# A change to a kernel

A Trainium2 kernel in raw Bass. Each change is traced through the code before it is run; then its result is given, and at the end why.

## The inputs

From the reference program:

~~~python
D_MODEL = 1024
BATCH = 1
SEQ = 512
DEPTH = 1
EPS = 1e-6
GLA_HEADS = 4
GLA_DK = 48
GLA_DV = 96
GLA_GATE_RANK = 16
GLA_GATE_NORM = 16.0
GLA_CHUNK = 64
DSA_HEADS = 6
DSA_DH = 64
IDX_HEADS = 4
IDX_DIM = 32
TOPK_MAX = 256
QUERY_BLOCK = 128
POOL_GROUPS = 4
POOL_GC = 64
POOL_WINDOWS = (2, 4, 8, 16)
REL_BUCKETS = 32
REL_MAX_DIST = 128
GLA_W = GLA_HEADS * GLA_DV
DSA_W = DSA_HEADS * DSA_DH
POOL_W = POOL_GROUPS * POOL_GC
D_MIX = GLA_W + DSA_W + POOL_W
IN_SIZES = (
    GLA_HEADS * GLA_DK,
    GLA_HEADS * GLA_DK,
    GLA_W,
    GLA_GATE_RANK,
    GLA_W,
    DSA_W,
    DSA_W,
    DSA_W,
    DSA_W,
    IDX_HEADS * IDX_DIM,
    IDX_DIM,
    IDX_HEADS,
    POOL_W,
    POOL_W,
)
IN_COLS = sum(IN_SIZES)
CHUNK = 64
D_CONV = D_MODEL
CONV_WIDTH = 31
D_SGU = D_MODEL
SGU_BLOCK = 128
SGU_GROUPS = 8
SGU_GROUP_DIM = D_SGU // SGU_GROUPS
D_IN = 2 * D_CONV + 2 * D_SGU + 2 * D_MODEL
N_EXPERTS = 32
TOP_K = 4
D_EXPERT = D_MODEL
SWIGLU_LIMIT = 7.0
SSD_CONV = 5
def setup_inputs(seed=0):
    out = dict(first_inputs(seed))
    for name, value in second_inputs(seed + 1).items():
        if name != "x":
            out[name + "_2"] = value
    for name, value in third_inputs(seed + 2).items():
        if name != "x":
            out[name + "_3"] = value
    return out
def setup_inputs(seed=0):
    import zlib
    import numpy as np
    out = dict(_drawn_inputs(seed))
    spreads = {}
    factors = {'rel_bias': 3.653,
     'b_in_2': 8.0,
     'conv_b_2': 6.629,
     'ln_a_g_2': 4.221,
     'ln_a_b_2': 8.0,
     'b_a_2': 6.771,
     'ln_v_g_2': 6.066,
     'ln_v_b_2': 8.0,
     'b_s_2': 2.95,
     'b_b_2': 7.835,
     'b_out_2': 2.959,
     'b_router_2': 4.763,
     'b_gu_2': 8.0,
     'b_dn_2': 7.074,
     'norm_mlp_w_3': 7.411,
     'd_skip_3': 64.0,
     'hg_norm_w_3': 21.168,
     'dt_bias_3': 3.712,
     'a_log_3': 3.621,
     'ssd_norm_w_3': 7.639}
    for name, (base, spread) in spreads.items():
        noise = np.random.default_rng([zlib.crc32(name.encode()), seed]).standard_normal(out[name].shape)
        drawn = base * np.exp(spread * noise) if base else spread * noise
        out[name] = __import__('jax').numpy.asarray(drawn.astype(out[name].dtype))
    for name, factor in factors.items():
        out[name] = (out[name] * factor).astype(out[name].dtype)
    return out
~~~

## The kernel

This version passes the check below. Parts that the changes do not touch are left out, as marked.

~~~python
import math
from contextlib import ExitStack
import numpy as np
import concourse.bass as bass
from concourse import mybir
ACT = mybir.ActivationFunctionType
ALU = mybir.AluOpType
AX = mybir.AxisListType.X
F32 = mybir.dt.float32
U32 = mybir.dt.uint32
P = 128
T = 512
D = 1024
KT = D // P
# ... lines 15 to 17 left out
GLA_H, GLA_DK, GLA_DV, GLA_RANK, GLA_CHUNK = 4, 48, 96, 16, 64
DSA_H, DSA_DH, IDX_H, IDX_DIM = 6, 64, 4, 32
# ... lines 20 to 25 left out
HALF = 512
# ... lines 27 to 33 left out
def constant_parts():
    i = np.arange(P)
    row, col = i[:, None], i[None, :]
# ... lines 37 to 62 left out
    at, where = 0, {}
# ... lines 64 to 78 left out
        self.bank = [ctx.enter_context(nc.psum_tensor(f"bank{i}", [P, 512], F32)) for i in range(8)]
        self.stage_n = 0
    def columns(self, name):
        at, n = column_places()[0][name]
        return self.table[:, at:at + n]
    def const(self, name, rows=P):
        at, n = self.where[name]
        return self.consts[0:rows, at:at + n]
def clear_used(nc, used):
# ... lines 88 to 91 left out
            n += 1
        nc.gpsimd.sem_clear(range(used[0], used[0] + n))
        del used[:n]
# ... lines 95 to 101 stand in the diff
    ctx.callback(USED.extend, [s.num for s in out])
    return out
def bufs(nc, ctx, prefix, **shapes):
    out = []
    for name, shape in shapes.items():
        out.append(ctx.enter_context(nc.sbuf_tensor(f"{prefix}_{name}", list(shape), F32)))
    return out
def columns(vector, n=P):
    return vector.rearrange("(t p) -> p t", p=n)
class Stream:
    def __init__(self, core, ctx, name, slots, pieces, side=None, first=None):
# ... lines 113 to 150 left out
class SevenProducts:
    HT = T // 2
    def __init__(self, core, ctx, stream, name, units, places, values, eager=(0,), whole=()):
# ... lines 154 to 156 left out
        self.count = 4 * len(units)
# ... lines 158 to 184 left out
    def split(self, n):
        return sum(m not in self.whole for m in range(n))
    def wait_product(self, engine, n, p):
        at = self.order(n).index(p)
# ... lines 189 to 251 left out
        at = self.split(n)
# ... lines 253 to 297 left out
        at = self.split(n)
# ... lines 299 to 303 left out
        tt = self.nc.vector.tensor_tensor
        (a11, a12), (a21, a22) = self.quadrants(self.weights_of(dve, n), n)
        s1, s2, s3, s4 = (self.S[:, n % 2, i] for i in range(4))
        at = self.split(n)
# ... lines 308 to 316 left out
        tt, at = self.nc.vector.tensor_tensor, 4 * self.sums_of[u]
# ... lines 318 to 339 left out
        tt, part = self.nc.vector.tensor_tensor, self.half_sum[:, n % 2, :]
        other = self.units[n // 4]["into"](2 * n + 1)
        at = self.split(n)
# ... lines 343 to 352 left out
        tt, part = self.nc.vector.tensor_tensor, self.half_sum[:, n % 2, :]
# ... lines 354 to 362 left out
def seven_products(core, ctx, stream, name, units, values, normed=(), places=None):
# ... lines 364 to 428 left out
        self.nc, self.parts, self.ones, self.places, self.bank = nc, parts, ones, places, bank
        self.count = sum(w.shape[1] // HALF for _, w, _ in parts)
# ... lines 431 to 473 left out
    def copy(self, act):
        act.wait_ge(self.turned, self.count)
        at = 0
        for _, w, out in self.parts:
            n = w.shape[1] // P
            self.nc.scalar.copy(out[:, 0:n], self.bank[:, at:at + n]).then_inc(self.copied, 1)
            at += n
def bcast_rows(row, n=P):
# ... lines 482 to 489 left out
    at, where = 0, {}
# ... lines 491 to 504 left out
        loaded, vectors_zeroed, vectors_loaded, turned, copied, ones_set, columns_turned, small = sems(
            nc, ctx, *(f"lx_{s}" for s in ("loaded", "vectors_zeroed", "vectors_loaded", "turned", "copied", "ones",
                                           "columns_turned", "small")))
        block = ctx.enter_context(nc.Block())
        parts = []
        for name, (at, n) in where.items():
# ... lines 511 to 592 left out
    def __init__(self, core, ctx, name, src, dst, ones, scratch, gain, bias=None, centre=False, func=None, eps=EPS,
                 ready=None, rstd=None, banks=(0, 1)):
        nc = core.nc
        self.core, self.src, self.dst, self.ones, self.gain, self.bias = core, src, dst, ones, gain, bias
# ... lines 597 to 620 left out
        nc, ones = self.core.nc, self.ones
# ... lines 622 to 630 left out
        nc, ones = self.core.nc, self.ones
# ... lines 632 to 713 left out
        self.nc, self.x, self.dst, self.ones, self.gain = nc, x, dst, ones, gain
# ... lines 715 to 744 left out
        vec = self.nc.vector
# ... lines 746 to 756 left out
        vec.scalar_tensor_tensor(out=self.rstd[:], in0=self.spread_ps[:], scalar=1.0 / D, in1=self.rstd[:], op0=ALU.mult,
                                 op1=ALU.add).then_inc(self.varied, 1)
# ... lines 759 to 763 left out
        vec = self.nc.vector
# ... lines 765 to 785 left out
        func(self.first, self.first, ACT.Exp, scale=-0.5).then_inc(self.first_inverted, 1)
# ... lines 787 to 824 left out
    B = core.bank
# ... lines 826 to 842 left out
        hidden, wh, wrow, top = bufs(nc, ctx, "sel", hidden=[P, P], wh=[P, TT, IDX_H], wrow=[IDX_H, T], top=[P, 8])
# ... lines 844 to 954 left out
            def after(instruction):
                dve.wait_ge(step, steps.by(instruction))
# ... lines 957 to 1000 left out
    B = core.bank
    CH = T // GLA_CHUNK
    C = GLA_CHUNK
    gq, gk, gv, gz, gate = (to[n] for n in ("gq", "gk", "gv", "gz", "ggate"))
# ... lines 1005 to 1011 left out
        loaded, zeroed, pe_done, act_done, dve_done, chained = sems(
            nc, ctx, "gla_loaded", "gla_zeroed", "gla_product", "gla_scalar", "gla_vector", "gla_state")
# ... lines 1014 to 1154 left out
def dsa_attend(core, to, ident, spare, bias, flip, windows, pick, y, pool_mix):
    nc = core.nc
    B = core.bank
    dq, dk, dv, gate = (to[n] for n in ("dq", "dk", "dv", "dgate"))
    units = [(t, h) for t in range(TT) for h in range(DSA_H)]
    N = len(units)
    with ExitStack() as ctx:
        R = 3
# ... lines 1163 to 1227 left out
            def after(instruction):
                dve.wait_ge(step, steps.by(instruction))
# ... lines 1230 to 1279 left out
class PoolMix:
    def __init__(self, core, ctx, to, pool_w, pool_scale, y):
        nc = core.nc
        self.core, self.u, self.gate, self.y = core, to["pu"], to["pgate"], y
# ... lines 1284 to 1287 left out
        self.loaded, self.step, self.pooled, self.mixed, self.scaled = sems(
            nc, ctx, "pool_loaded", "pool_step", "pool_pooled", "pool_mixed", "pool_scaled")
# ... lines 1290 to 1295 left out
    def sums(self, dve):
# ... lines 1297 to 1299 left out
        def after(instruction):
            dve.wait_ge(self.step, steps.by(instruction))
# ... lines 1302 to 1306 left out
        for k, window in enumerate(WINDOWS):
            tile, row = k // 2, 64 * (k % 2)
# ... lines 1309 to 1335 left out
def mix_out(core, xT, y_gla, y_dsa, y_pool):
    nc = core.nc
    B = core.bank
    parts = [(y_gla, h, GLA_DV) for h in range(4)] + [(y_dsa, k, P) for k in range(3)] + [(y_pool, k, P) for k in range(2)]
    with ExitStack() as ctx:
# ... lines 1341 to 1348 left out
        def _(pe):
            pieces = [stream.take(pe) for _ in range(3)]
            weights = [(w, j) for w in pieces for j in range(w.shape[1])]
# ... lines 1352 to 1390 left out
ALPHA = 2.0 ** 0.25
N_EXPERTS, TOP_K, D_EXPERT = 32, 4, 1024
SWIGLU_LIMIT, SWIGLU_ALPHA = 7.0, 1.702
# ... lines 1394 to 1399 stand in the diff
    B = core.bank
    evict = [evict] * passes if isinstance(evict, tuple) else evict
    with ExitStack() as ctx:
        copied = dict(zip(("scalar", "vector"), sems(nc, ctx, f"{name}_by_scalar", f"{name}_by_vector")))
# ... lines 1404 to 1455 left out
        biased, done = sems(nc, ctx, f"{name}_biased", f"{name}_done")
# ... lines 1457 to 1466 left out
    B = core.bank
# ... lines 1468 to 1471 left out
    bank = lambda n: B[n % 8 if n < SIX else (n - SIX) % 6]
# ... lines 1473 to 1599 left out
    B = core.bank
# ... lines 1601 to 1603 left out
        loaded = core.gating_loaded
# ... lines 1605 to 1691 left out
        (sums,) = bufs(nc, ctx, "ao", sums=[P, 4, T])
# ... lines 1693 to 1701 left out
    B = core.bank
# ... lines 1703 to 1751 left out
def second_block(core, a, xT, hT, ident, ones, early_ctx):
    nc = core.nc
    c = second_columns(core)
    mod = core.mod2
    finish_modulation(core, "mod2", mod, c["b_mod"])
# ... lines 1757 to 1763 stand in the diff
    NE = N_EXPERTS
    SH = [P, TT, NE]
    wr, br, number, upto, part = gate
# ... lines 1767 to 1777 stand in the diff
                                              "chosen", "counted", "expert_known", "listed", "steps_known",
                                              "first_known", "first_picked", "first_out")))
        xb1, xb2 = first_operands(hT)
# ... lines 1781 to 1783 left out
        nth, pos, _, inside, _ = place_tables(hT)
# ... lines 1785 to 1857 left out
        def _(dve):
# ... lines 1859 to 1861 left out
            def after(instruction):
                dve.wait_ge(step, steps.by(instruction))
            tt, wide = nc.vector.tensor_tensor, lambda ap, shape: ap.to_broadcast(shape)
# ... lines 1865 to 1909 left out
            after(nc.vector.tensor_scalar(split[:], n_big[:], float(P), None, ALU.mult))
            after(tt(beyond, met[:, :, 1:2], split[:, 1:2].unsqueeze(1).to_broadcast([P, TT, 1]), ALU.subtract))
            for t in range(TT):
# ... lines 1913 to 1918 stand in the diff
            after(tt(more[:], upto_small[:, NE - 1:NE], upto_big[:, NE - 1:NE], ALU.subtract))
            after(nc.vector.tensor_scalar(passed[:], upto_small[:], 2.0, -2.0, ALU.mult, ALU.add))
            after(tt(passed[:], passed[:], wide(more[:], [P, NE]), ALU.is_le))
            after(tt(passed[:], passed[:], n_small[:], ALU.mult))
            after(nc.vector.memset(passed[:, 0:2], 0.0))
# ... lines 1924 to 1951 stand in the diff
    xb2 = spare[:, 5:7, :].rearrange("p a (k c) -> p (a k) c", c=P)
    return xb1, xb2
def place_tables(spare):
# ... lines 1955 to 1961 stand in the diff
    C = SMALL
    gu, dn, gu_v, dn_v, gu_loaded, dn_loaded = weights
    parts = (slice(0, C), slice(C, 2 * C))
    big_v = rows_dram[0:SMALL_AT + 2 * P, :].rearrange("(b c) d -> b c d", c=P)
# ... lines 1966 to 1972 stand in the diff
        htm = dn[:, 1].rearrange("p (t d) -> p t d", t=TT)
        first_hidT2 = spare[:, 5:7, :].rearrange("p a t -> p (a t)")
        placed = 16 * TT * TOP_K
        hidT1, hidT2, yb1, yb2 = rows1.rearrange("p (j h c) -> p j h c", h=2, c=C), rows2, hid1, hid2
        gu_used = [sems(nc, ctx, *(f"moe_gu_used{x}{q}" for q in range(4))) for x in range(2)]
# ... lines 1978 to 1994 stand in the diff
        def _(sp):
            def load_gu(x, i, quarters=range(4)):
                e = expert_of(sp, x, i + 1)
                for q in quarters:
                    sp.wait_ge(gu_used[x][q], i + 1)
                    sp.dma_start(gu[:, 4 * x + q], gu_v[bass.ds(e, 1), :, 2 * q:2 * q + 2, :].rearrange(
                        "a p k n -> (a p) k n")).then_inc(gu_loaded[x][q], 16)
            def load_dn(x, i, used, parts=range(2)):
                e = expert_of(sp, x, i)
                for c in parts:
                    if used is not None:
                        sp.wait_ge(dn_used[c], used)
                    sp.dma_start(dn[:, c].rearrange("p (k n) -> p k n", n=D), dn_v[
                        bass.ds(e, 1), :, 4 * c:4 * c + 4, :].rearrange("a p k n -> (a p) k n")).then_inc(dn_loaded[c], 16)
# ... lines 2009 to 2015 left out
            last = last_of(sp)
            with sp.Fori(1, last) as i:
                load_gu(0, i)
# ... lines 2019 to 2026 stand in the diff
                pool.wait_ge(rows_known, TT * (j + 1))
                for t in range(TT):
# ... lines 2029 to 2032 left out
        def _(pe):
# ... lines 2034 to 2038 left out
            def turn_rows2(i):
                pe.wait_ge(rows2_loaded, 16 * i)
                turn(rows2, (5, 6), rows2_turned)
            def turn_rows1(i):
                pe.wait_ge(rows1_loaded, 32 * i)
                turn(rows1, (7,), rows1_turned)
            def turn_hid2(i, first):
                pe.wait_ge(hid2_made, 2 * i + 2)
# ... lines 2047 to 2055 stand in the diff
                    pe.wait_ge(xb2_made, 2 * i)
                    pe.wait_ge(read_out, 3 * i)
                for q in range(4):
                    pe.wait_ge(gu_loaded[0][q], 16 * i + 16)
                    for n in range(4):
                        if q == 0 and n == 2 and not first:
                            pe.wait_ge(yb2_made, 2 * i)
                        k = 2 * q + n % 2
                        kk = n % 2
                        for bank, col in (((0, 0), (1, E)), ((2, HALF), (3, E + HALF)))[n // 2]:
                            mm = nc.tensor.matmul(B[bank][:], xb2[:, k, :], gu[:, q, kk, col:col + HALF],
                                                  start=(k == 0), stop=False)
                    if q < 3:
                        mm.then_inc(gu_used[0][q], 1)
                pe.wait_ge(bias2_loaded, 16 * i + 16)
                for r, bank in enumerate((0, 2, 1, 3)):
                    mm = nc.tensor.matmul(B[bank][:], ones[32 * r:32 * r + 1, :], bias[0][32 * r:32 * r + 1, :], start=False,
                                          stop=True)
                mm.then_inc(gu_used[0][3], 1)
            def gate_up1(i, first):
                if not first:
                    pe.wait_ge(xb1_made, i)
                pe.wait_ge(read_out, 3 * i + 1)
                for q in range(4):
                    pe.wait_ge(gu_loaded[1][q], 16 * i + 16)
                    for kk in range(2):
                        k = 2 * q + kk
                        for bank, col in ((0, 0), (1, E)):
                            for h, part in enumerate(parts):
                                mm = nc.tensor.matmul(B[bank][part, :], xb1[:, k % 4, k // 4, :],
                                                      gu[:, 4 + q, kk, col + h * HALF:col + (h + 1) * HALF],
                                                      start=(k == 0), stop=False, skip_group_check=True)
                    if q < 3:
                        mm.then_inc(gu_used[1][q], 1)
                pe.wait_ge(bias1_loaded, 16 * i + 16)
                for r in range(4):
                    mm = nc.tensor.matmul(B[r // 2][parts[r % 2], :], ones[32 * r:32 * r + 1, 0:C],
                                          bias[1][32 * r:32 * r + 1, :], start=False, stop=True, skip_group_check=True)
                mm.then_inc(gu_used[1][3], 1)
            def down2(i, first):
                left = first_hidT2 if first else hidT2
                pe.wait_ge(read_out, 3 * i + 2)
                for c in range(2):
                    pe.wait_ge(dn_loaded[c], 32 * i + 16)
                    pe.wait_ge(hidT2_made, 2 * i + 1 + c)
                    for j in range(4):
                        k = 4 * c + j
                        for n in range(2):
                            mm = nc.tensor.matmul(B[2 + n][:], left[:, k * P:(k + 1) * P],
# ... lines 2105 to 2120 stand in the diff
            def second_half(i, first):
                gate_up1(i, first)
                turn_hid2(i, first)
# ... lines 2124 to 2127 left out
            def step_units(i, first):
                gate_up2(i, False)
                turn_hid1(i)
# ... lines 2131 to 2144 stand in the diff
                act.dma_start(rows2[:], big_v[bass.ds(i, 1), :, :].rearrange("a c n -> (a c) n")).then_inc(
                    rows2_loaded, 16)
            def load_rows1(i):
                for h, part in enumerate(parts):
                    act.dma_start(rows1[part, :], small_v[bass.ds(i, 1), :, h * HALF:(h + 1) * HALF].rearrange(
                        "a c n -> (a c) n")).then_inc(rows1_loaded, 16)
# ... lines 2151 to 2164 left out
            def sigmoid(count, into):
                act.wait_ge(clipped, count)
                nc.scalar.activation(into, g, ACT.Sigmoid, scale=SWIGLU_ALPHA).then_inc(sig_made, 1)
            def hidden2_out(i, first):
                act.wait_ge(hid2_turned, i + 1)
                for c in range(2):
                    nc.scalar.copy((first_hidT2 if first else hidT2)[:, c * HALF:(c + 1) * HALF], B[5 + c][:]).then_inc(hidT2_made, 1)
            def hidden1_out(done):
                act.wait_ge(hid1_turned, done)
                nc.scalar.copy(rows1, B[7][:]).then_inc(hidT1_made, 1)
            def results2_out(i):
                act.wait_ge(dn_used[1], 2 * i + 1)
                for n in range(2):
                    nc.scalar.copy(yb2[:, n * HALF:(n + 1) * HALF], B[2 + n][:]).then_inc(yb2_made, 1)
                act.wait_ge(yb2_made, 2 * i + 2)
                act.dma_start(big_v[bass.ds(i, 1), :, :].rearrange("a c n -> (a c) n"), yb2[:]).then_inc(stored2, 16)
            def results1_out(done):
                act.wait_ge(dn_used[1], 2 * done)
                nc.scalar.copy(yb1, B[4][:]).then_inc(yb1_made, 1)
                act.wait_ge(yb1_made, done)
                for h, part in enumerate(parts):
                    act.dma_start(small_v[bass.ds(done - 1, 1), :, h * HALF:(h + 1) * HALF].rearrange(
                        "a c n -> (a c) n"), yb1[part, :]).then_inc(stored1, 16)
            def step_units(i, first):
# ... lines 2189 to 2206 left out
                act.wait_ge(gu_used[1][3], i + 1)
                load_bias1(e1)
                if first:
                    rows2_out(i + 1)
                results2_out(i)
                load_rows2(i + 2)
# ... lines 2213 to 2231 stand in the diff
            vec = nc.vector
            STEPS = 6
            def hidden(i, third, gate, up, used, hid, made, before):
                def after(instruction, n):
                    instruction.then_inc(step, 1)
                    dve.wait_ge(step, STEPS * i + 2 * third + n)
                if before is not None:
                    dve.wait_ge(*before)
                dve.wait_ge(used, i + 1)
                vec.tensor_scalar(g, gate[:], SWIGLU_LIMIT, None, ALU.min).then_inc(clipped, 1)
                vec.tensor_scalar(u, up[:], SWIGLU_LIMIT, -SWIGLU_LIMIT, ALU.min, ALU.max).then_inc(read_out, 1)
                dve.wait_ge(read_out, 3 * i + third + 1)
                after(vec.tensor_scalar(u, u, 1.0, None, ALU.add), 1)
                dve.wait_ge(sig_made, 3 * i + third + 1)
                after(vec.tensor_tensor(g, g, hid, ALU.mult), 2)
                vec.tensor_tensor(hid, u, g, ALU.mult).then_inc(made, 1)
# ... lines 2248 to 2251 left out
            nth, pos, here, inside, chosen_row = place_tables(spare)
# ... lines 2253 to 2255 left out
            for j in range(TOP_K):
# ... lines 2257 to 2259 left out
                for t in range(TT):
                    vec.tensor_copy(row[TOP_K * t + j][:], chosen_row[:, t, j:j + 1]).then_inc(rows_known, 1)
            for j in range(TOP_K):
# ... lines 2263 to 2272 stand in the diff
    SLOTS = len(core.combine_gathered)
    N = TT * TOP_K
    with ExitStack() as ctx:
        rows, total, bias, shareT = bufs(nc, ctx, "combine", rows=[P, SLOTS, D], total=[P, TT, D],
                                         bias=[N_EXPERTS, D], shareT=[N_EXPERTS, T])
        gathered = core.combine_gathered
        added, used, turned, scaled, loaded, share_turned, share_copied = sems(
            nc, ctx, *(f"combine_{s}" for s in ("added", "used", "turned", "scaled", "loaded", "share_turned", "share_copied")))
# ... lines 2281 to 2309 left out
        def _(pe):
# ... lines 2311 to 2315 left out
            for k in range(KT):
                nc.tensor.matmul(B[k][:], bias[:, k * P:(k + 1) * P], shareT[:], start=True, stop=False,
                                 skip_group_check=True)
# ... lines 2319 to 2324 left out
        def _(act):
            act.wait_ge(share_turned, 1)
            nc.scalar.copy(shareT[:], B[0][0:N_EXPERTS, :]).then_inc(share_copied, 1)
            for k in range(KT):
                nc.scalar.activation(xT[:, k, :], xT[:, k, :], ACT.Copy, scale=ALPHA).then_inc(scaled, 1)
def experts(core, a, xT, hT, ident, ones, mod, c):
    nc = core.nc
    with ExitStack() as s:
# ... lines 2333 to 2339 stand in the diff
            gu, dn = bufs(nc, w, "moe", gu=[P, 8, 2, 2 * D_EXPERT], dn=[P, 2, 4 * D])
            gu_loaded = [sems(nc, w, *(f"moe_gu_loaded{x}{q}" for q in range(4))) for x in range(2)]
            dn_loaded = sems(nc, w, *(f"moe_dn_loaded{q}" for q in range(2)))
            early = w.enter_context(ExitStack())
            gate = bufs(nc, early, "route", wr=[P, KT, N_EXPERTS], br=[P, N_EXPERTS], number=[P, 1], upto=[P, P], part=[P, T])
            (gate_loaded,) = sems(nc, early, "route_loaded")
            weights = (gu, dn, a["w_gu_2"][0].rearrange("e (k p) n -> e p k n", p=P),
                       a["w_dn_2"][0].rearrange("e (k p) n -> e p k n", p=P), gu_loaded, dn_loaded)
            def first_units(sp):
                wr, br, number, upto, _ = gate
# ... lines 2350 to 2353 left out
                sp.dma_start(upto[:], core.const("upto")).then_inc(gate_loaded, 16)
                for x in range(2):
                    for q in range(4):
                        sp.dma_start(gu[:, 4 * x + q], weights[2][x, :, 2 * q:2 * q + 2, :]).then_inc(gu_loaded[x][q], 16)
            scratch = dn[:, 0].rearrange("p (k t) -> p k t", t=T)
            n6 = Norm(core, early, "n6", xT, xT, ones, scratch, c["post1_g"], c["post1_b"], centre=True, eps=LN_EPS,
# ... lines 2360 to 2369 stand in the diff
SSD_ROWS = SSD_BACK + SSD_H
XBC = 1024 + 2 * SSD_G * SSD_N
XT = XBC // P
HG_H = 8
LB_FLOOR = 1e-30
class Steps:
    def __init__(self, core, ctx, dt_bias, a_log, wd_source, ones, ident, rows_dram, columns):
        nc = core.nc
        self.nc, self.B = nc, core.bank
        self.dt_bias, self.a_log, self.wd_source, self.ones, self.ident = dt_bias, a_log, wd_source, ones, ident
        self.rows_dram, self.columns, self.reset_source = rows_dram, columns, core.const("reset128", SSD_ROWS)
        R = SSD_ROWS
        (self.wd, self.reset, self.dt, self.la, self.G, self.V, self.I, self.tmp, self.tmp2, self.neg, self.diag) = bufs(
            nc, ctx, "st", wd=[P, KT, R], reset=[R, T], dt=[R, T], la=[R, T], G=[R, T], V=[R, T], I=[R, T], tmp=[R, T],
            tmp2=[R, T], neg=[R, 1], diag=[R, TT, R])
# ... lines 2385 to 2412 left out
    def turn(self, pe, first, second):
        R = SSD_ROWS
        pe.wait_ge(self.rows_ready, 1)
        for i, (bank, rows) in enumerate(((first, self.dt), (first, self.G), (second, self.V))):
# ... lines 2417 to 2442 left out
        vec, tt = self.nc.vector, self.nc.vector.tensor_tensor
        dt, la, G, V, I, tmp, tmp2 = (x[:] for x in (self.dt, self.la, self.G, self.V, self.I, self.tmp, self.tmp2))
        def after(instruction):
            dve.wait_ge(self.step, steps.by(instruction))
# ... lines 2447 to 2456 left out
        after(vec.scalar_tensor_tensor(out=dt, in0=dt, scalar=0.0, in1=tmp, op0=ALU.max, op1=ALU.add))
# ... lines 2458 to 2468 left out
    def weigh(self, dve):
        vec = self.nc.vector
        dve.wait_ge(self.from_act, 2)
        vec.tensor_tensor(self.V[:], self.V[:], self.dt[:], ALU.mult)
        for c in range(TT):
            last = vec.tensor_scalar(self.diag[:, c, :], self.ident[0:SSD_ROWS, 0:SSD_ROWS], self.tmp2[:, c:c + 1], None,
# ... lines 2475 to 2477 left out
        vec, R = self.nc.vector, SSD_ROWS
        dve.wait_ge(self.turned, 1)
        parts = lambda bank, i: bank[:, i * TT * R:(i + 1) * TT * R].rearrange("p (c h) -> p c h", h=R)
        dT, shift, WT, CD = self.columns
# ... lines 2482 to 2487 left out
    B = core.bank
# ... lines 2489 to 2566 left out
    B = core.bank
# ... lines 2568 to 2599 left out
def ssd_direction(core, d, xbc, x_tm, b_tm, scores, columns, y, rows_dram, hT, zw, z_loaded, z_load, zs):
    nc = core.nc
    B = core.bank
    H = SSD_H
# ... lines 2604 to 2606 left out
    dT, shift, WT, CD = (x[:, :, SSD_BACK * d:SSD_BACK * d + H] for x in columns)
# ... lines 2608 to 2663 left out
            def after(instruction):
                dve.wait_ge(step, steps.by(instruction))
# ... lines 2666 to 2762 left out
    at = KT * P // 2 * d + P // 2 * k
    return rows_dram[at:at + P // 2, :].rearrange("r (two t) -> (r two) t", two=2)
def hgrn_inputs(core, stream, hT, f, q, gate, v_tm, K, total, lower, y_ssd, zs, ssd_gain, ones, kept_dram):
    nc = core.nc
    B = core.bank
# ... lines 2768 to 2770 left out
    with ExitStack() as ctx:
# ... lines 2772 to 2784 left out
        FORGET, BACK, VALUE, QUERY, GATE = range(5)
# ... lines 2786 to 2935 left out
    B = core.bank
# ... lines 2937 to 3180 left out
    B = core.bank
    with ExitStack() as ctx:
        eps_col, sums = bufs(nc, ctx, "hn", eps=[P, 1], sums=[P, 4, T])
        eps_set, squared, summed, logged, inverted, normed, done = sems(
            nc, ctx, *(f"hn_{s}" for s in ("eps", "squared", "summed", "logged", "inverted", "normed", "done")))
# ... lines 3186 to 3287 left out
            def after(instruction):
                dve.wait_ge(step, steps.by(instruction))
# ... lines 3290 to 3468 left out
~~~

## The check

Each version is built for the chip and then run in the instruction-level simulator with its race detector on. The run must end, and the outputs must be finite and agree with the reference within bounds. A version can fail by a data race, a semaphore race, a deadlock, NaN or inf, wrong values, a read of memory that it has not written, or a refusal by the build. The simulator fills memory that was never written with NaN and refuses most reads of bytes that still belong to an earlier tile.

## Change 1, to the kernel above

~~~diff
--- before.py
+++ after.py
@@ -95,7 +95,7 @@
     nc.all_engine_barrier()
 USED = []
 def sems(nc, ctx, *names):
-    if len(USED) > 80:
+    if len(USED) > 80 or USED and len(names) >= 38:
         clear_used(nc, USED)
     out = [ctx.enter_context(nc.semaphore(n)) for n in names]
     assert not {s.num for s in out} & set(USED)
@@ -1394,6 +1394,7 @@
 SMALL = 64
 MAX_STEPS, MIN_STEPS = N_EXPERTS, -(-T * TOP_K // (P + SMALL))
 SMALL_AT = MAX_STEPS * P
+SPILL, SPILL_AT = 32, SMALL_AT + (MAX_STEPS + 1) * SMALL
 N_TABLE = (SMALL_AT + (MAX_STEPS + 2) * SMALL) // P
 def linear(core, stream, name, passes, src, evict, stacked=False, more=None, background=None, normed=()):
     nc = core.nc
@@ -1757,7 +1758,7 @@
     second_mixer(core, a, xT, hT, ident, ones, mod, c)
     early_ctx.close()
     experts(core, a, xT, hT, ident, ones, mod, c)
-def route(core, spare, hT, ident, ones, gate, loaded, rows_dram, row, weight, share, unit_expert, n_steps,
+def route(core, spare, hT, ident, ones, gate, loaded, rows_dram, row, weight, share, unit_expert, last_step,
           normed, loads):
     nc = core.nc
     B = core.bank
@@ -1767,11 +1768,11 @@
     htm = spare.rearrange("p (t d) -> p t d", t=TT)
     with ExitStack() as ctx:
         (fold, lg, top, gt, eq, rank, need, ex, tot, n_e, n_big, n_small, upto_big, upto_small,
-         big_at, small_at, split, passed, more, expert, size) = bufs(
+         big_at, small_at, split, passed, more, expert, size, spill, tail, n_lead, shift, last, tail_expert) = bufs(
             nc, ctx, "route", fold=[P, NE], lg=SH, top=[P, TT, 8], gt=SH, eq=SH,
             rank=SH, need=[P, TT, 1], ex=SH, tot=[P, TT, 1], n_e=[P, NE], n_big=[P, NE], n_small=[P, NE],
             upto_big=[P, NE], upto_small=[P, NE], big_at=[P, NE], small_at=[P, NE], split=[P, NE], passed=[P, NE], more=[P, 1], expert=[P, 2],
-            size=[P, NE])
+            size=[P, NE], spill=[P, NE], tail=[P, NE], n_lead=[P, NE], shift=[P, NE], last=[P, 1], tail_expert=[P, 1])
         (folded, parted, logits, turned, copied, step, shifted, exped, chosen, counted, expert_known, listed,
          steps_known, first_known, first_picked, first_out) = sems(
             nc, ctx, *(f"route_{s}" for s in ("folded", "parted", "logits", "turned", "copied", "step", "shifted", "exped",
@@ -1913,6 +1914,15 @@
                 nc.vector.tensor_scalar(first_rows[:, t, P:], slot[:, 0:SMALL], beyond[:, t, :], None,
                                         ALU.is_equal).then_inc(first_known, 1)
             after(tt(n_small[:], n_e[:], split[:], ALU.is_gt))
+            after(tt(passed[:], n_e[:], split[:], ALU.subtract))
+            after(tt(spill[:], n_small[:], n_big[:], ALU.min))
+            after(nc.vector.scalar_tensor_tensor(out=spill[:], in0=passed[:], scalar=float(SPILL), in1=spill[:],
+                                                 op0=ALU.is_le, op1=ALU.mult))
+            after(nc.vector.memset(spill[:, 0:2], 0.0))
+            after(nc.vector.tensor_tensor_scan(passed[:], ones[:, 0:NE], spill[:], 0.0, ALU.mult, ALU.add))
+            after(nc.vector.scalar_tensor_tensor(out=spill[:], in0=passed[:], scalar=1.0, in1=spill[:],
+                                                 op0=ALU.is_equal, op1=ALU.mult))
+            after(tt(n_small[:], n_small[:], spill[:], ALU.subtract))
             after(nc.vector.memset(n_small[:, 1:2], 1.0))
             after(nc.vector.tensor_tensor_scan(upto_big[:], ones[:, 0:NE], n_big[:], 0.0, ALU.mult, ALU.add))
             after(nc.vector.tensor_tensor_scan(upto_small[:], ones[:, 0:NE], n_small[:], 0.0, ALU.mult, ALU.add))
@@ -1924,28 +1934,54 @@
             after(tt(n_big[:], n_big[:], passed[:], ALU.add))
             after(tt(n_small[:], n_small[:], passed[:], ALU.subtract))
             after(nc.vector.tensor_scalar(split[:], n_big[:], float(P), None, ALU.mult))
-            after(nc.vector.tensor_tensor_scan(upto_big[:], ones[:, 0:NE], n_big[:], 0.0, ALU.mult, ALU.add))
+            after(nc.vector.tensor_scalar(tail[:], n_big[:], 1.0, None, ALU.min))
+            after(nc.vector.memset(tail[:, 0:2], 0.0))
+            after(tt(tail[:], tail[:], spill[:], ALU.add))
+            after(nc.vector.reduce_max(more[:], tail[:], AX))
+            after(tt(tail[:], tail[:], wide(more[:], [P, NE]), ALU.is_equal))
+            after(nc.vector.tensor_tensor_scan(passed[:], ones[:, 0:NE], tail[:], 0.0, ALU.mult, ALU.add))
+            after(nc.vector.scalar_tensor_tensor(out=tail[:], in0=passed[:], scalar=1.0, in1=tail[:],
+                                                 op0=ALU.is_equal, op1=ALU.mult))
+            after(nc.vector.tensor_scalar(passed[:], passed[:], 0.0, None, ALU.is_equal))
+            after(nc.vector.reduce_sum(tail_expert[:], passed[:], AX))
+            after(tt(n_lead[:], n_big[:], tail[:], ALU.subtract))
+            after(nc.vector.tensor_tensor_scan(upto_big[:], ones[:, 0:NE], n_lead[:], 0.0, ALU.mult, ALU.add))
             after(nc.vector.tensor_tensor_scan(upto_small[:], ones[:, 0:NE], n_small[:], 0.0, ALU.mult, ALU.add))
+            after(nc.vector.tensor_scalar(last[:], upto_small[:, NE - 1:NE], -1.0, None, ALU.add))
+            after(tt(last[:], last[:], upto_big[:, NE - 1:NE], ALU.max))
             for x, upto_x in enumerate((upto_big, upto_small)):
                 after(tt(passed[:], upto_x[:], wide(number[:], [P, NE]), ALU.is_le))
                 after(nc.vector.reduce_sum(expert[:, x:x + 1], passed[:], AX))
+            after(tt(tail_expert[:], tail_expert[:], expert[:, 0:1], ALU.subtract))
+            after(tt(more[:], number[:], last[:], ALU.is_equal))
+            after(nc.vector.scalar_tensor_tensor(out=expert[:, 0:1], in0=tail_expert[:], scalar=more[:], in1=expert[:, 0:1],
+                                                 op0=ALU.mult, op1=ALU.add))
             nc.vector.tensor_scalar(expert[:], expert[:], float(NE - 1), None, ALU.min).then_inc(expert_known, 1)
-            nc.vector.tensor_tensor(n_steps[:, 0:1], upto_big[0:1, NE - 1:NE], upto_small[0:1, NE - 1:NE],
-                                    ALU.max).then_inc(steps_known, 1)
-            dve.wait_ge(steps_known, 1)
-            nc.vector.tensor_scalar(n_steps[:, 1:2], n_steps[:, 0:1], 1.0, None, ALU.subtract).then_inc(steps_known, 1)
-            after(tt(big_at[:], upto_big[:], n_big[:], ALU.subtract))
+            nc.vector.tensor_copy(last_step[:, 0:1], last[0:1, :]).then_inc(steps_known, 1)
+            nc.vector.tensor_scalar(last_step[:, 1:2], last[0:1, :], 1.0, None, ALU.subtract).then_inc(steps_known, 1)
+            after(tt(shift[:], wide(last[:], [P, NE]), upto_big[:], ALU.subtract))
+            after(nc.vector.scalar_tensor_tensor(out=shift[:], in0=shift[:], scalar=float(P), in1=tail[:], op0=ALU.mult,
+                                                 op1=ALU.mult))
+            after(tt(big_at[:], upto_big[:], n_lead[:], ALU.subtract))
+            after(nc.vector.tensor_scalar(n_lead[:], n_lead[:], float(P), None, ALU.mult))
             after(nc.vector.tensor_scalar(big_at[:], big_at[:], float(P), -1.0, ALU.mult, ALU.add))
             after(tt(small_at[:], upto_small[:], n_small[:], ALU.subtract))
             after(nc.vector.tensor_scalar(small_at[:], small_at[:], float(SMALL), float(SMALL_AT - 1), ALU.mult, ALU.add))
+            after(nc.vector.tensor_scalar(passed[:], small_at[:], -1.0, float(SPILL_AT - 1), ALU.mult, ALU.add))
+            after(tt(passed[:], passed[:], spill[:], ALU.mult))
+            after(tt(small_at[:], small_at[:], passed[:], ALU.add))
             after(tt(small_at[:], small_at[:], split[:], ALU.subtract))
             after(tt(small_at[:], small_at[:], big_at[:], ALU.subtract))
+            after(tt(small_at[:], small_at[:], shift[:], ALU.subtract))
             for x in range(2):
                 dve.wait_ge(listed, x + 1)
                 nc.vector.tensor_copy(unit_expert[x], B[2 + x][0:1, 0:MAX_STEPS + 1]).then_inc(steps_known, 1)
             after(tt(inside, pos, split[:].unsqueeze(1).to_broadcast(SH), ALU.is_gt))
             after(tt(inside, inside, small_at[:].unsqueeze(1).to_broadcast(SH), ALU.mult))
+            after(tt(gt[:], pos, n_lead[:].unsqueeze(1).to_broadcast(SH), ALU.is_gt))
+            after(tt(gt[:], gt[:], shift[:].unsqueeze(1).to_broadcast(SH), ALU.mult))
             after(tt(pos, pos, big_at[:].unsqueeze(1).to_broadcast(SH), ALU.add))
+            after(tt(pos, pos, gt[:], ALU.add))
             after(tt(pos, pos, inside, ALU.add))
 def first_operands(spare):
     xb1 = spare[:, 3, :].rearrange("p (j h c) -> p j h c", h=2, c=SMALL)
@@ -1955,7 +1991,7 @@
     tables = spare[:, 4, :].rearrange("p (n t e) -> p n t e", n=4, e=N_EXPERTS)
     chosen_row = spare[:, 2, 3 * P:3 * P + TT * TOP_K].rearrange("p (t j) -> p t j", j=TOP_K)
     return (*(tables[:, n] for n in range(4)), chosen_row)
-def expert_blocks(core, weights, spare, ident, ones, b_gu, unit_expert, n_steps, rows_dram, row, weight, share):
+def expert_blocks(core, weights, spare, ident, ones, b_gu, unit_expert, last_step, rows_dram, row, weight, share):
     nc = core.nc
     B = core.bank
     E = D_EXPERT
@@ -1966,7 +2002,13 @@
     small_v = rows_dram[SMALL_AT:, :].rearrange("(b c) d -> b c d", c=C)
     bias_v = b_gu.rearrange("e (r n) -> e r n", r=4)
     with ExitStack() as ctx:
+        QUARTER = D // 4
         rows2, hid2, bias = bufs(nc, ctx, "moe", rows2=[P, D], hid2=[P, D], bias=[P, HALF])
+        quarter = lambda n: slice(SPILL * n, SPILL * (n + 1))
+        by_quarter = lambda ap: ap.rearrange("p (c g r) -> p c g r", g=4, r=SPILL)
+        rows3 = rows2[:, 0:QUARTER]
+        xb3, hid3, hidT3, yb3 = (first_operands(spare)[1][:, 2 * n:2 * n + 2, :].rearrange("p k c -> p (k c)") for n in range(4))
+        late_dn = gu[:, 0:2].rearrange("p c k n -> p c (k n)")
         g, u, hid1, _, rows1 = (spare[:, n, :] for n in range(5))
         xb1, xb2 = first_operands(spare)
         bias = (bias, spare[:, 7, :])
@@ -1978,17 +2020,19 @@
         dn_used = sems(nc, ctx, *(f"moe_dn_used{c}" for c in range(2)))
         (rows2_loaded, rows1_loaded, rows2_turned, rows1_turned, xb2_made, xb1_made, bias2_loaded, bias1_loaded, clipped, read_out, step,
          sig_made, hid2_made, hid1_made, hid2_turned, hid1_turned, hidT2_made, hidT1_made, yb2_made, yb1_made, stored2,
-         stored1, all_in, table_step, rows_known) = sems(
+         stored1, all_in, table_step, rows_known, late_loaded, rows3_loaded, rows3_turned, xb3_made, gated3, clipped3, read_out3,
+         step3, sig3_made, hid3_made, hid3_turned, hidT3_made, down3_done, yb3_made, stored3) = sems(
             nc, ctx, *(f"moe_{s}" for s in (
                 "rows2_loaded", "rows1_loaded", "rows2_turned", "rows1_turned", "xb2_made", "xb1_made", "bias2_loaded", "bias1_loaded",
                 "clipped", "read_out", "step", "sig_made", "hid2_made", "hid1_made", "hid2_turned", "hid1_turned",
                 "hidT2_made", "hidT1_made", "yb2_made", "yb1_made", "stored2", "stored1", "all_in", "table_step",
-                "rows_known")))
+                "rows_known", "late_loaded", "rows3_loaded", "rows3_turned", "xb3_made", "gated3", "clipped3", "read_out3",
+                "step3", "sig3_made", "hid3_made", "hid3_turned", "hidT3_made", "down3_done", "yb3_made", "stored3")))
         block = ctx.enter_context(nc.Block())
-        def count(engine):
-            return engine.value_load(n_steps[0:1, 0:1], min_val=MIN_STEPS, max_val=MAX_STEPS)
         def last_of(engine):
-            return engine.value_load(n_steps[0:1, 1:2], min_val=MIN_STEPS - 1, max_val=MAX_STEPS - 1)
+            return engine.value_load(last_step[0:1, 0:1], min_val=MIN_STEPS - 1, max_val=MAX_STEPS - 1)
+        def before_last(engine):
+            return engine.value_load(last_step[0:1, 1:2], min_val=MIN_STEPS - 2, max_val=MAX_STEPS - 2)
         def expert_of(engine, x, i):
             return engine.value_load(unit_expert[x][0:1, bass.ds(i, 1)], min_val=0, max_val=N_EXPERTS - 1)
         @block.sync
@@ -2019,8 +2063,16 @@
                 load_dn(0, i, 2 * i)
                 load_gu(1, i)
                 load_dn(1, i, 2 * i + 1)
+            sp.wait_ge(rows2_loaded, 16 * last + 16)
+            for g in range(4):
+                sp.dma_start(rows3[quarter(g), :], rows_dram[SPILL_AT:SPILL_AT + SPILL, g * QUARTER:(g + 1) * QUARTER]).then_inc(
+                    rows3_loaded, 16)
             load_dn(0, last, 2 * last)
-            load_dn(1, last, 2 * last + 1)
+            e = expert_of(sp, 1, last)
+            for c in range(2):
+                sp.wait_ge(gu_used[0][c], last + 2)
+                sp.dma_start(late_dn[:, c].rearrange("p (k n) -> p k n", n=D), dn_v[
+                    bass.ds(e, 1), :, 4 * c:4 * c + 4, :].rearrange("a p k n -> (a p) k n")).then_inc(late_loaded, 16)
         @block.gpsimd
         def _(pool):
             for j in range(TOP_K):
@@ -2047,9 +2099,12 @@
                 if not first:
                     pe.wait_ge(xb2_made, 2 * i + 2)
                 turn(hid2, (5, 6), hid2_turned)
-            def turn_hid1(done):
+            def turn_hid1(done, tail=False):
                 pe.wait_ge(hid1_made, done)
-                pe.wait_ge(xb1_made, done)
+                if tail:
+                    pe.wait_ge(clipped3, 1)
+                else:
+                    pe.wait_ge(xb1_made, done)
                 turn(hid1, (7,), hid1_turned)
             def gate_up2(i, first):
                 if not first:
@@ -2105,16 +2160,21 @@
                                                   dn[:, c, j * D + n * HALF:j * D + (n + 1) * HALF], start=(k == 0),
                                                   stop=(k == KT - 1))
                     mm.then_inc(dn_used[c], 1)
-            def down1(done, before):
+            def down1(done, before, tail=False):
                 pe.wait_ge(hidT1_made, done)
                 if before is not None:
                     pe.wait_ge(yb1_made, before)
+                if tail:
+                    pe.wait_ge(late_loaded, 32)
+                    pe.wait_ge(yb3_made, 1)
+                w = late_dn if tail else dn
                 for c in range(2):
-                    pe.wait_ge(dn_loaded[c], 32 * done)
+                    if not tail:
+                        pe.wait_ge(dn_loaded[c], 32 * done)
                     for j in range(4):
                         for h, part in enumerate(parts):
                             mm = nc.tensor.matmul(B[4][part, :], hidT1[:, j, c, :],
-                                                  dn[:, c, j * D + h * HALF:j * D + (h + 1) * HALF],
+                                                  w[:, c, j * D + h * HALF:j * D + (h + 1) * HALF],
                                                   start=(c == 0 and j == 0), stop=(c == 1 and j == 3),
                                                   skip_group_check=True)
                     mm.then_inc(dn_used[c], 1)
@@ -2131,14 +2191,62 @@
                 turn_rows2(i + 1)
                 down1(i, None if first else i - 1)
                 second_half(i, False)
+            def turn3(left, bank, done):
+                for c in range(2):
+                    mm = nc.tensor.transpose(B[bank][:, c * P:(c + 1) * P], left[:, c * P:(c + 1) * P], ident[:])
+                mm.then_inc(done, 1)
+            def gate_up3():
+                left = by_quarter(xb3)
+                pe.wait_ge(xb3_made, 1)
+                for k in range(KT):
+                    for x in range(2):
+                        for g in range(4):
+                            mm = nc.tensor.matmul(B[(7, 1)[x]][quarter(g), 0:QUARTER], left[:, k % 2, k // 2, :],
+                                                  gu[:, k // 2, k % 2, x * E + g * QUARTER:x * E + (g + 1) * QUARTER],
+                                                  start=(k == 0), stop=False, skip_group_check=True)
+                    if k in (1, 3):
+                        mm.then_inc(gu_used[0][k // 2], 1)
+                for x in range(2):
+                    for g in range(4):
+                        r = 2 * x + g // 2
+                        mm = nc.tensor.matmul(B[(7, 1)[x]][quarter(g), 0:QUARTER], ones[32 * r:32 * r + 1, 0:SPILL],
+                                              bias[0][32 * r:32 * r + 1, g % 2 * QUARTER:(g % 2 + 1) * QUARTER], start=False,
+                                              stop=True, skip_group_check=True)
+                mm.then_inc(gated3, 1)
+            def down3():
+                left = by_quarter(hidT3)
+                pe.wait_ge(hidT3_made, 1)
+                for k in range(KT):
+                    for g in range(4):
+                        at = k % 4 * D + g * QUARTER
+                        mm = nc.tensor.matmul(B[4][quarter(g), 0:QUARTER], left[:, k % 2, k // 2, :],
+                                              dn[:, k // 4, at:at + QUARTER], start=(k == 0), stop=(k == KT - 1),
+                                              skip_group_check=True)
+                mm.then_inc(down3_done, 1)
             gate_up2(0, True)
             second_half(0, True)
             step_units(1, True)
-            n = count(pe)
-            with pe.Fori(2, n) as i:
+            last = last_of(pe)
+            with pe.Fori(2, last) as i:
                 step_units(i, False)
-            turn_hid1(n)
-            down1(n, last_of(pe))
+            gate_up2(last, False)
+            pe.wait_ge(rows3_loaded, 64)
+            turn3(rows3, 5, rows3_turned)
+            turn_hid1(last)
+            down1(last, before_last(pe))
+            pe.wait_ge(read_out, 3 * last + 1)
+            gate_up3()
+            turn_hid2(last, True)
+            down2(last, False)
+            pe.wait_ge(hid3_made, 1)
+            pe.wait_ge(hidT2_made, 2 * last + 2)
+            turn3(hid3, 5, hid3_turned)
+            pe.wait_ge(yb1_made, last)
+            down3()
+            pe.wait_ge(read_out3, 1)
+            gate_up1(last, False)
+            turn_hid1(last + 1, True)
+            down1(last + 1, None, True)
         @block.scalar
         def _(act):
             def load_rows2(i):
@@ -2213,19 +2321,43 @@
             load_bias2(expert_of(act, 0, 0))
             load_bias1(expert_of(act, 1, 0))
             act.wait_ge(core.rows_placed, placed)
+            def step_tail(i):
+                hidden1_out(i)
+                act.wait_ge(stored2, 16 * i)
+                sigmoid(3 * i + 1, hid2[:, 0:HALF])
+                act.wait_ge(rows3_turned, 1)
+                nc.scalar.copy(xb3, B[5][:, 0:QUARTER]).then_inc(xb3_made, 1)
+                results1_out(i)
+                sigmoid(3 * i + 2, hid2[:, HALF:])
+                act.wait_ge(rows2_loaded, 16 * (i + 1))
+                hidden2_out(i, False)
+                act.wait_ge(clipped3, 1)
+                nc.scalar.activation(hid3, g[:, 0:QUARTER], ACT.Sigmoid, scale=SWIGLU_ALPHA).then_inc(sig3_made, 1)
+                results2_out(i)
+                act.wait_ge(hid3_turned, 1)
+                nc.scalar.copy(hidT3, B[5][:, 0:QUARTER]).then_inc(hidT3_made, 1)
+                act.wait_ge(down3_done, 1)
+                nc.scalar.copy(yb3, B[4][:, 0:QUARTER]).then_inc(yb3_made, 1)
+                act.wait_ge(yb3_made, 1)
+                for n in range(4):
+                    act.dma_start(rows_dram[SPILL_AT:SPILL_AT + SPILL, n * QUARTER:(n + 1) * QUARTER],
+                                  yb3[quarter(n), :]).then_inc(stored3, 16)
+                act.wait_ge(stored1, 32 * i)
+                sigmoid(3 * i + 3, hid1)
+                hidden1_out(i + 1)
             load_rows2(1)
             step_units(0, True)
-            n = count(act)
-            with act.Fori(1, n) as i:
+            last = last_of(act)
+            with act.Fori(1, last) as i:
                 step_units(i, False)
-            hidden1_out(n)
-            results1_out(n)
-            act.wait_ge(stored1, 32 * n)
-            act.wait_ge(stored2, 16 * n)
-            act.wait_ge(rows2_loaded, 16 * (n + 1))
-            act.wait_ge(rows1_loaded, 32 * n)
-            act.wait_ge(bias2_loaded, 16 * n + 16)
-            act.wait_ge(bias1_loaded, 16 * n + 16)
+            step_tail(last)
+            results1_out(last + 1)
+            act.wait_ge(stored1, 32 * last + 32)
+            act.wait_ge(stored2, 16 * last + 16)
+            act.wait_ge(stored3, 64)
+            act.wait_ge(rows1_loaded, 32 * last)
+            act.wait_ge(bias2_loaded, 16 * last + 16)
+            act.wait_ge(bias1_loaded, 16 * last + 16)
             act.sem_inc(all_in, 1)
         @block.vector
         def _(dve):
@@ -2263,10 +2395,29 @@
                 listed(vec.tensor_scalar(here, nth, float(j + 1), None, ALU.is_equal))
                 listed(vec.tensor_tensor(inside, here, share[:], ALU.mult))
                 listed(vec.reduce_sum(weight[:, :, j:j + 1], inside, AX))
+            def hidden3():
+                def after(instruction, n):
+                    instruction.then_inc(step3, 1)
+                    dve.wait_ge(step3, n)
+                gate, up, hid = g[:, 0:QUARTER], u[:, 0:QUARTER], hid3
+                dve.wait_ge(gated3, 1)
+                vec.tensor_scalar(gate, B[7][:, 0:QUARTER], SWIGLU_LIMIT, None, ALU.min).then_inc(clipped3, 1)
+                vec.tensor_scalar(up, B[1][:, 0:QUARTER], SWIGLU_LIMIT, -SWIGLU_LIMIT, ALU.min, ALU.max).then_inc(
+                    read_out3, 1)
+                dve.wait_ge(read_out3, 1)
+                after(vec.tensor_scalar(up, up, 1.0, None, ALU.add), 1)
+                dve.wait_ge(sig3_made, 1)
+                after(vec.tensor_tensor(gate, gate, hid, ALU.mult), 2)
+                vec.tensor_tensor(hid, up, gate, ALU.mult).then_inc(hid3_made, 1)
             step_units(0, True)
-            n = count(dve)
-            with dve.Fori(1, n) as i:
+            last = last_of(dve)
+            with dve.Fori(1, last) as i:
                 step_units(i, False)
+            hidden(last, 0, B[0], B[1], gu_used[0][3], hid2[:, 0:HALF], hid2_made, (hid1_made, last))
+            hidden(last, 1, B[2], B[3], gu_used[0][3], hid2[:, HALF:], hid2_made, (hid2_made, 2 * last + 1))
+            dve.wait_ge(hid2_made, 2 * last + 2)
+            hidden3()
+            hidden(last, 2, B[0], B[1], gu_used[1][3], hid1, hid1_made, (hid3_made, 1))
 def combine(core, rows_dram, row, weight, share, ident, b_dn, gain, xT):
     nc = core.nc
     B = core.bank
@@ -2333,7 +2484,7 @@
         weight, share = bufs(nc, s, "ex", weight=[P, TT, TOP_K], share=[P, TT, N_EXPERTS])
         lists = s.enter_context(nc.sbuf_tensor("ex_lists", [1, 2 * MAX_STEPS + 4], mybir.dt.int32))
         unit_expert = [lists[:, x * (MAX_STEPS + 1):(x + 1) * (MAX_STEPS + 1)] for x in range(2)]
-        n_steps = lists[:, 2 * MAX_STEPS + 2:]
+        last_step = lists[:, 2 * MAX_STEPS + 2:]
         row = [s.enter_context(nc.sbuf_tensor(f"ex_row{n}", [P, 1], mybir.dt.uint32)) for n in range(TT * TOP_K)]
         rows_dram = a["y_dram"]
         with ExitStack() as w:
@@ -2360,10 +2511,10 @@
                       rstd=gate[-1])
             n7 = Norm(core, early, "n7", xT, hT, ones, scratch, mod[:, 32:40], mod[:, 24:32], centre=True, eps=LN_EPS,
                       ready=n6)
-            route(core, dn[:, 1], hT, ident, ones, gate, gate_loaded, rows_dram, row, weight, share, unit_expert, n_steps,
+            route(core, dn[:, 1], hT, ident, ones, gate, gate_loaded, rows_dram, row, weight, share, unit_expert, last_step,
                   (n6, n7), first_units)
             early.close()
-            expert_blocks(core, weights, hT, ident, ones, a["b_gu_2"][0], unit_expert, n_steps, rows_dram, row, weight, share)
+            expert_blocks(core, weights, hT, ident, ones, a["b_gu_2"][0], unit_expert, last_step, rows_dram, row, weight, share)
         combine(core, rows_dram, row, weight, share, ident, a["b_dn_2"][0], mod[:, 40:48], xT)
 SSD_H, SSD_DH, SSD_N, SSD_G, SSD_CONV = 16, 64, 128, 2, 5
 SSD_BACK = 32
~~~

### Trace

1. Hunks in order.
- `sems`: clears `USED` also when 38 or more names are asked.
- Constants: `SPILL` = 32, `SPILL_AT` = 4096 + 33·64 = 6208.
- `route`: `last_step` replaces `n_steps`; new buffers `spill, tail, n_lead, shift, last, tail_expert`; DVE arithmetic for a spilled expert, a tail unit and row addresses.
- `expert_blocks`: views `rows3` (in `rows2`), `xb3, hid3, hidT3, yb3` (slices of `xb2`), `late_dn` (`gu[:, 0:2]`); 15 new semaphores; `last_of`, `before_last`.
- SP: loads `rows3` from `rows_dram[SPILL_AT:…]` and `late_dn`.
- PE: `turn3` (bank 5), `gate_up3` (banks 7, 1), `down3` (bank 4), unrolled last step.
- ACT: `step_tail`. DVE: `hidden3` and unrolled `hidden` calls.
- `experts`: rename.

2. Semaphores. The large call names 25 + 15 = 40 ≥ 38, so `clear_used` runs before the allocation and before `nc.Block()`, ending in `nc.all_engine_barrier()`. It clears only released numbers, so live ones such as `gu_loaded` keep their counts.

3. Shapes. `N_TABLE` covers 4096 + 34·64 = 6272 rows; spill rows 6208..6239 lie inside, in small block 33. `xb2` is `[128, 8, 128]`; each new view takes two k-slices, 256 columns = `QUARTER`. `late_dn[:, c]` holds 2·2048 = 4096 = 4·D elements, the size of `dn[:, c]`. SBUF growth is under 600 bytes per partition.

4. Loop counts, with L = `last`. Old loops ran to n = last + 1; new ones end at step L−1 and the tail does step L. `MIN_STEPS` = 11, so L ≥ 10. For L = 10: ACT's step 9 issues `load_rows2(11)`, the 11th load, 176 = `16 * last + 16`, which SP awaits. `gu_used[0][c]` is 11 after `gate_up2(10)`; `gate_up3` raises it to 12 = `last + 2` at k = 1 and k = 3, after its last reads of `gu[:, 0]` and `gu[:, 1]`. So `late_dn` overwrites only consumed weights.

5. `rows3` overwrites `rows2`. Is the 11th load of `rows2` still read? `turn_rows2(i + 1)` last runs in step 9 for load 10; the tail has no `turn_rows2`. The wait of load 11 on that turn is in lines left out. SP's wait on 176 orders the two DMA writes. The later `rows2` alias `hidT2` is written by `hidden2_out(10)` after `hid2_turned`, which PE raises after `turn3(rows3…)`. Ordered.

6. `xb2` slices. `xb3` is copied after `rows3_turned`, raised by a transpose after `gate_up2(last)`. The Trainium skill, "TensorE: Matmul & The Clock Gate", states that matmuls start and end in program order, so the reads of `xb2` are over. `turn_hid2(last, True)` drops the `xb2_made` wait; bank 5 is instead freed by `xb3_made`, awaited in `gate_up3`. `down2(last, False)` uses `hidT2`, so `first_hidT2` does not touch these slices. The second `turn3` waits `hidT2_made` = 22, the end of ACT's bank 5 and 6 copies.

7. Banks 7 and 1 against other engines. `gate_up3` follows `down1(last)`, which waits `hidT1_made` = 10, the copy out of bank 7; bank 1 is free after `read_out` = 31. `gate_up1(last)` writes banks 0 and 1 after `read_out3`, and bank 0 was read before count 31. `turn_hid1(last + 1, True)` waits `clipped3` for bank 7. Bank 4: `down3` after `yb1_made` = 10, the final `down1` after `yb3_made`. `dn_used[1]` runs 20, 21, 22 as `results1_out(10)`, `results2_out(10)`, `results1_out(11)` expect; `down3` reads `dn` after `down2` waited 336, and no later load overwrites `dn`.

8. Deadlock walk. ACT waits `clipped3`; this needs `gated3` (PE needs `xb3_made`, given earlier by ACT) and DVE past `hid2_made` = 22 (needs sigmoid 32, earlier on ACT). PE's `hid3_made` needs `sig3_made`, which ACT gives before `results2_out`, whose `dn_used[1]` = 21 comes from `down2`, before that PE wait. `late_loaded` depends only on `gate_up3` and on `load_dn(0, last)`. No cycle.

9. Is the spill block written before SP reads it? Token rows there come only from the scatter, for tokens with `pos > split` of the expert marked in `spill`, which needs `n_e − split ≤ 32`. Rows beyond that count, or all 32 without a spill, are not scattered. The same holds for partly filled blocks elsewhere; the lines that prepare `y_dram` are left out. Each token row stays in its own transpose column and output partition, and the printed address arithmetic points no token at an unfilled row. The order after the scatter holds through `rows2_loaded`, as ACT waits `rows_placed` first. No finding from printed lines.

10. Addresses. For the spilled expert `tail` = min(n_big, 1) + 1 = 2, the maximum, so it becomes the tail. A token with `pos > split` gets pos + big_at + shift + (SPILL_AT − 1 − split − big_at − shift) = SPILL_AT − 1 + pos − split, first row 6208. Its last big block gets `shift` = (last − upto_big)·128 above `n_lead`·128, landing in block `last`; `expert[last, 0]` is replaced by `tail_expert`. `last` = max(small count − 1, lead count) covers both lists. Consistent. The two `last_step` writes read `last`, long settled, and write different words.

11. Bias matmuls in `gate_up3`. x = 0, bank 7: g = 0, 1 use r = 0, g = 2, 3 use r = 1; x = 1, bank 1: r = 2, 2, 3, 3. Operands `ones[32 * r:32 * r + 1, …]` start at partition 32r, so these are different row tiles issued back to back into one bank with no wait. The Trainium skill, "PSUM — Partial Sum Buffer", quotes that different row tiles cannot access one bank at once, and measures the error per bank × quadrant. Here r = 0 writes quadrants 0, 1 and r = 1 writes quadrants 2, 3, so no bank × quadrant is shared across row tiles. `start=(k == 0)` clears only its own quadrant. Output at partition 96 is a listed tile position.

12. Bias lifetime. `bias[0]` holds step 10's values if its 11th load is the last; the final wait is 176 and `step_tail` issues none. `gate_up2(10)` waits for 176.

13. DVE and ACT on `g`, `u`, `hid1`. `hidden3` writes `g` after `hid2_made` = 22; the gate product waits `sig3_made`; the last `hidden` waits `hid3_made`. `sigmoid(33, hid1)` overwrites `yb1` after `stored1` = 320. `sigmoid(31)` follows `stored2` = 160. `hidden1_out(10)` overwrites `rows1`; `rows1_loaded` ends at 320, consumed by `turn_rows1(10)`, whose place is left out. `results2_out(10)` writes `hid2` after `down2`, past `turn_hid2`. `stored3` writes the spill rows after a chain that began at `rows3_loaded` = 64.

14. Weighing. No certain fault appears. Possible ones, in order: NaN read from unscattered spill rows, then the left-out preparation of `xb1` for step L, then row tiles sharing a bank. The riskiest new access is the `late_dn` load over `gu[:, 0:2]`, closed by `sp.wait_ge(gu_used[0][c], last + 2)`. The forecast is a pass.

Verdict before the run: it passes the check (chance of passing: 62 in 100).

### Result

The version passed the check. It also gave the right result on a Trainium2 chip.

## Why change 1 passed

A near version failed with a data race:

~~~text
PsumBankConflict: PSUM bank conflict (core 0): PE WRITE(bank7) and the earlier PE WRITE(bank7) both use PSUM bank 7, partitions 0-31, and nothing orders them: the earlier instruction is PE instruction #3904 and engine PE is only synchronized with PE instructions through #3823. PSUM collision: two Tensor Engine matmuls from different row tiles (stationary operands at SBUF partitions 0 and 64, tiling mode 32x32) write the same PSUM bank quadrant (partitions 0-31 and 0-31) without ordering. The PE array runs different row tiles of one tiling mode concurrently; on trn2 this is NRT error 1004 (PSUM_COLLISION) at 4 or more fp32 columns per matmul and silently wrong sums at 1-2 columns.
[cut]
~~~

From that version to this one (the hunks that bear on the fault; one other is left out):

~~~diff
--- before.py
+++ after.py
@@ -2202,5 +2202,5 @@
                     for x in range(2):
                         for g in range(4):
-                            mm = nc.tensor.matmul(B[7][quarter(g), x * QUARTER:(x + 1) * QUARTER], left[:, k % 2, k // 2, :],
+                            mm = nc.tensor.matmul(B[(7, 1)[x]][quarter(g), 0:QUARTER], left[:, k % 2, k // 2, :],
                                                   gu[:, k // 2, k % 2, x * E + g * QUARTER:x * E + (g + 1) * QUARTER],
                                                   start=(k == 0), stop=False, skip_group_check=True)
@@ -2210,5 +2210,5 @@
                     for g in range(4):
                         r = 2 * x + g // 2
-                        mm = nc.tensor.matmul(B[7][quarter(g), x * QUARTER:(x + 1) * QUARTER], ones[32 * r:32 * r + 1, 0:SPILL],
+                        mm = nc.tensor.matmul(B[(7, 1)[x]][quarter(g), 0:QUARTER], ones[32 * r:32 * r + 1, 0:SPILL],
                                               bias[0][32 * r:32 * r + 1, g % 2 * QUARTER:(g % 2 + 1) * QUARTER], start=False,
                                               stop=True, skip_group_check=True)
@@ -2235,4 +2235,5 @@
             turn_hid1(last)
             down1(last, before_last(pe))
+            pe.wait_ge(read_out, 3 * last + 1)
             gate_up3()
             turn_hid2(last, True)
@@ -2243,4 +2244,5 @@
             pe.wait_ge(yb1_made, last)
             down3()
+            pe.wait_ge(read_out3, 1)
             gate_up1(last, False)
             turn_hid1(last + 1, True)
@@ -2401,5 +2403,5 @@
                 dve.wait_ge(gated3, 1)
                 vec.tensor_scalar(gate, B[7][:, 0:QUARTER], SWIGLU_LIMIT, None, ALU.min).then_inc(clipped3, 1)
-                vec.tensor_scalar(up, B[7][:, QUARTER:2 * QUARTER], SWIGLU_LIMIT, -SWIGLU_LIMIT, ALU.min, ALU.max).then_inc(
+                vec.tensor_scalar(up, B[1][:, 0:QUARTER], SWIGLU_LIMIT, -SWIGLU_LIMIT, ALU.min, ALU.max).then_inc(
                     read_out3, 1)
                 dve.wait_ge(read_out3, 1)
~~~

The tightest place is the bias loop of `gate_up3`. With `r = 2 * x + g // 2`, the stationary operand `ones[32 * r:32 * r + 1, 0:SPILL]` starts at partition 0, 32, 64 or 96, four row tiles issued with no wait.

The message gives the rule: different row tiles of one tiling mode may not write one bank quadrant unordered. The Trainium skill, "PSUM — Partial Sum Buffer", measures this per bank × quadrant but quotes a stricter vendor rule for the whole bank. This version breaks only the stricter form, and its chip result was right.

The near version wrote both `x` into `B[7]`, so `quarter(0)` received r = 0 and r = 2: operands at partitions 0 and 64, output partitions 0-31, likely the reported pair. `B[(7, 1)[x]]` gives each bank quadrant a single bias row tile. The older `gate_up1` is protected likewise by `B[r // 2][parts[r % 2], :]`.

Bank 1 then needs guards. `pe.wait_ge(read_out, 3 * last + 1)` holds `gate_up3` until VectorE has read `B[1]`, and `pe.wait_ge(read_out3, 1)` holds `gate_up1`.

A further fault that the printed message does not name: in one bank, as in the near version, the second `start=(k == 0)` would also clear the written-bits of the first group.

The trace in hindsight. The forecast was right. Step 11 decided it by listing r per bank and quadrant; step 7 closed both bank 1 waits. Step 14 ranked row tiles last, though the near version failed exactly there.

Step 8 is false in "`late_loaded` depends only on `gate_up3` and on `load_dn(0, last)`": SP first waits `rows2_loaded` ≥ `16 * last + 16`, 176 for `last` = 10. ACT's loop supplies it, so no cycle follows.

Steps 5, 9 and 13 rested on left-out lines: the wait before load 11, the preparation of `y_dram`, the place of `turn_rows1`. The pass settles these, and the `xb1` doubt, for the tested inputs.

To carry over. When back-to-back matmuls of one tiling mode take stationary operands from different start partitions, list the output bank and quadrant for each one and check that no pair is shared without ordering. When a group moves to another bank, check the waits on that bank's previous reader and next writer.
